# A change to a kernel

A Trainium2 kernel in Tile. Each change is traced through the code before it is run; then its result is given, and at the end why.

## The inputs

From the reference program:

~~~python
D_MODEL = 1024
BATCH = 1
SEQ = 512
DEPTH = 2
CTX_LEN = 256
GRID_W = 64
N_MIXERS = 2
EXPAND = 2
D_INNER = EXPAND * D_MODEL
MLSTM_HEADS = 4
MLSTM_HEAD_DIM = D_INNER // MLSTM_HEADS
CHUNK = 64
CONV_K = 3
FOURIER_GROUPS = 8
FOURIER_GROUP_DIM = D_INNER // FOURIER_GROUPS
N_MLSTM_LAYERS = (DEPTH + 1) // 2
N_FOURIER_LAYERS = DEPTH // 2
LAST_MLSTM = ((DEPTH - 1) // N_MIXERS) * N_MIXERS
EPS = 1e-6
kernel_name = "mlstm_fourier_hybrid_dit_prefix"
H = MLSTM_HEADS
DH = MLSTM_HEAD_DIM
_drawn_inputs = setup_inputs
def setup_inputs(seed: int = 0) -> dict:
    key = jax.random.key(seed)
    ks = jax.random.split(key, 24)
    nA, nB, E = N_MLSTM_LAYERS, N_FOURIER_LAYERS, D_INNER
    nrm = jax.random.normal
    return {
        "x": nrm(ks[0], (BATCH, SEQ, D_MODEL), jnp.float32),
        "c": nrm(ks[1], (BATCH, D_MODEL), jnp.float32),
        "ctx": nrm(ks[2], (BATCH, CTX_LEN, D_MODEL), jnp.float32),
        "c_ctx": nrm(ks[3], (D_MODEL,), jnp.float32),
        "norm_g": 1.0 + 0.1 * nrm(ks[4], (DEPTH, D_MODEL), jnp.float32),
        "w_ada": nrm(ks[5], (DEPTH, D_MODEL, 3 * D_MODEL), jnp.float32) * D_MODEL ** -0.5,
        "b_ada": 0.02 * nrm(ks[6], (DEPTH, 3 * D_MODEL), jnp.float32),
        "m_w_in": nrm(ks[7], (nA, D_MODEL, 3 * E), jnp.float32) * D_MODEL ** -0.5,
        "m_conv_w": nrm(ks[8], (nA, CONV_K, CONV_K, 1, E), jnp.float32) / CONV_K,
        "m_conv_b": 0.02 * nrm(ks[9], (nA, E), jnp.float32),
        "m_w_q": nrm(ks[10], (nA, H, DH, DH), jnp.float32) * DH ** -0.5,
        "m_w_k": nrm(ks[11], (nA, H, DH, DH), jnp.float32) * DH ** -0.5,
        "m_w_if": nrm(ks[12], (nA, 2, 3, E, 2 * H), jnp.float32) * (3 * E) ** -0.5,
        "m_b_i": 0.1 * nrm(ks[13], (nA, 2, H), jnp.float32),
        "m_b_f": jnp.linspace(3.0, 6.0, H, dtype=jnp.float32) + 0.1 * nrm(ks[14], (nA, 2, H), jnp.float32),
        "m_ln_w": 1.0 + 0.1 * nrm(ks[15], (nA, E), jnp.float32),
        "m_skip": 1.0 + 0.1 * nrm(ks[16], (nA, E), jnp.float32),
        "m_w_out": nrm(ks[17], (nA, E, D_MODEL), jnp.float32) * E ** -0.5,
        "f_w_in": nrm(ks[18], (nB, D_MODEL, 2 * E), jnp.float32) * D_MODEL ** -0.5,
        "f_w_out": nrm(ks[19], (nB, E, D_MODEL), jnp.float32) * E ** -0.5,
        "norm_f": 1.0 + 0.1 * nrm(ks[20], (D_MODEL,), jnp.float32),
    }
def setup_inputs(seed=0):
    import zlib
    import numpy as np
    out = dict(_drawn_inputs(seed))
    spreads = {}
    factors = {'m_conv_b': 3.11, 'm_b_i': 25.484}
    for name, (base, spread) in spreads.items():
        noise = np.random.default_rng([zlib.crc32(name.encode()), seed]).standard_normal(out[name].shape)
        drawn = base * np.exp(spread * noise) if base else spread * noise
        out[name] = __import__('jax').numpy.asarray(drawn.astype(out[name].dtype))
    for name, factor in factors.items():
        out[name] = (out[name] * factor).astype(out[name].dtype)
    return out
~~~

## The kernel

This version passes the check below. Parts that the changes do not touch are left out, as marked.

~~~python
from contextlib import ExitStack
import numpy as np
import concourse.bass as bass
import concourse.tile as tile
from concourse import mybir
from concourse._compat import with_exitstack
F32 = mybir.dt.float32
F32R = mybir.dt.float32r
AF = mybir.ActivationFunctionType
ALU = mybir.AluOpType
PSUM = bass.MemoryType.PSUM
DRAM = bass.MemoryType.DRAM
P = 128
D = 1024
KD = D // P
NL = 512
NCX = 256
NT = NL + NCX
E = 2048
CT = E // P
H = 4
DH = E // H
GRID_W = 64
GROUPS = 8
GD = E // GROUPS
EPS = 1e-6
NEG = -1e30
ADA_BUFS = 4
C_ID, C_SRG, C_SLI, C_SLF, C_S2, C_MF, C_MR, C_END = 0, 128, 144, 208, 272, 274, 402, 530
def shape_constants():
    c = np.zeros((P, C_END), np.float64)
    c[:, C_ID:C_ID + P] = np.eye(P)
# ... lines 33 to 52 left out
def hybrid_kernel(ctx: ExitStack, tc: tile.TileContext, I, out, dbg=None):
    nc = tc.nc
    te, ve, sc, gp, sy = nc.tensor, nc.vector, nc.scalar, nc.gpsimd, nc.sync
    dbg = dbg or {}
    def pool(name, side=None, space=None, stack=ctx):
        kw = dict(name=name, bufs=1, reuse_waits="tile")
        if side:
            kw["side"] = side
        if space is not None:
            kw["space"] = space
        return stack.enter_context(tc.tile_pool(**kw))
    def f32(ap):
        return ap.bitcast(F32)
    def mm3(ps, lh, ll, rh, rl, start, stop):
        te.matmul(ps, lhsT=lh, rhs=rh, start=start, stop=False)
        te.matmul(ps, lhsT=lh, rhs=rl, start=False, stop=False)
        te.matmul(ps, lhsT=ll, rhs=rh, start=False, stop=stop)
    def split(src, hi, lo, he=None, le=None):
        (sc.copy if he is None else he.tensor_copy)(out=hi, in_=src)
        (le or gp).tensor_tensor(out=lo, in0=src, in1=f32(hi), op=ALU.subtract)
    const = pool("const")
    dram = pool("dram", space=DRAM)
    psum = pool("psum", space=PSUM)
    def ps(tag, bufs, cols=512):
        return psum.tile([P, cols], F32, tag=tag, bufs=bufs, name=tag)
    mm = lambda cols=512: ps("mm", 4, cols)
    tp = lambda cols=512: ps("tp", 2, cols)
    v_d = dram.tile([NT, E], F32, name="v_d")
    xh_d = dram.tile([CT, P, NT], F32, name="xh_d")
    m_d = dram.tile([H, DH, DH], F32, name="m_d")
    g1_d = dram.tile([CT, P, NL], F32, name="g1_d")
    g2_d = dram.tile([CT, P, NL], F32, name="g2_d")
    kap_d = dram.tile([2 * H, NT], F32, name="kap_d")
    cst = const.tile([P, C_END], F32, name="cst")
    sy.dma_start(out=cst, in_=I["cst"])
    ident = cst[:, C_ID:C_ID + P]
    def tr(out_, in_):
        n = in_.shape[0]
        te.transpose(out_, in_=in_, identity=ident[0:n, 0:n])
    ones = const.tile([P, P], F32, name="ones")
    gp.memset(ones, 1.0)
    nhalf = const.tile([P, 1], F32, name="nhalf")
    gp.memset(nhalf, -0.5)
    def rstd_of(dst, src, scale):
        n = src.shape[-1]
        ve.tensor_scalar(out=dst, in0=src, scalar1=scale, scalar2=EPS, op0=ALU.mult, op1=ALU.add)
        gp.tensor_tensor(out=dst, in0=dst, in1=nhalf.broadcast_to([P, n]), op=ALU.pow)
    k2_st = ExitStack()
    K2 = pool("K2", "left", stack=k2_st)
    fold = K2.tile([P, CT, 32], F32, name="fold")
    gp.memset(fold, 0.0)
    wif = K2.tile([P, 3, CT, 32], F32, name="wif")
    gp.memset(wif, 0.0)
    acol = const.tile([P, 2, KD, 2], F32, name="acol")
    a1col = const.tile([P, 2, KD], F32, name="a1col")
    silT = const.tile([P, KD, 32], F32, name="silT")
    gp.memset(silT, 0.0)
    pcol = const.tile([P, 272], F32, name="pcol")
    g0b = const.tile([P, D], F32, name="g0b")
    g1b = const.tile([P, D], F32, name="g1b")
# ... lines 113 to 115 left out
    hhi = [hTp.tile([P, NL], F32R, name=f"hhi{k}") for k in range(KD)]
    hlo = [hTp.tile([P, NL], F32R, name=f"hlo{k}") for k in range(KD)]
    chi = [hCp.tile([P, NCX], F32R, name=f"chi{k}") for k in range(KD)]
    clo = [hCp.tile([P, NCX], F32R, name=f"clo{k}") for k in range(KD)]
    a1_st, a2_st = ExitStack(), ExitStack()
    A1 = pool("A1", "right", stack=a1_st)
    A2 = pool("A2", "left", stack=a2_st)
    def load_q(h):
        w = {}
        for nm in "qk":
            w[nm] = []
            for t in range(4):
                w[nm].append(A1.tile([P, DH], F32, tag=f"w{nm}", bufs=8, name=f"w{nm}"))
                sy.dma_start(out=w[nm][t], in_=I[f"m_w_{nm}"][0, h, t * P:(t + 1) * P, :])
        return w
    wqk = {0: load_q(0)}
    prow = A2.tile([P, P], F32, name="prow")
    prow2 = A2.tile([P, P], F32, name="prow2")
    prow3 = A2.tile([P, P], F32, name="prow3")
    r128 = lambda ap: ap.rearrange("(t p) -> t p", p=P)
    for r0, n, src in (
        (0, 8, r128(I["c"][0])), (8, 8, r128(I["c_ctx"])),
# ... lines 138 to 145 left out
    adaw = lambda: A2.tile([P, D], F32, tag="adaw", bufs=ADA_BUFS, name="adaw")
    wrow = adaw()
    sy.dma_start(out=wrow[0:96, :], in_=I["m_w_if"].rearrange("o r t (c e) g -> (o r t c) (e g)", e=P))
    wqk[1] = load_q(1)
    xs = [A2.tile([P, D], F32, name=f"xs{i}") for i in range(6)]
    for i in range(2):
        sy.dma_start(out=xs[i], in_=I["ctx"][0, i * P:(i + 1) * P, :])
    for i in range(4):
        sy.dma_start(out=xs[2 + i], in_=I["x"][0, i * P:(i + 1) * P, :])
    def ada_load(half):
        w = []
        for k in range(KD):
            w.append(adaw())
            sy.dma_start(out=w[k], in_=I["w_ada"][0, k * P:(k + 1) * P, half * D:(half + 1) * D])
        return w
    NG, BA, CB, LW, SK, CW = 16, 32, 80, 96, 112, 128
    def params():
        pp = tp()
        tr(pp[:, 0:P], prow)
        tr(pp[:, P:2 * P], prow2)
        tr(pp[:, 2 * P:2 * P + 16], prow3[0:16, :])
        ve.tensor_copy(out=pcol, in_=pp[:, 0:272])
        sg_c = A2.tile([P, 16], F32, name="sg_c")
        sc.activation(out=sg_c, in_=pcol[:, 0:16], func=AF.Sigmoid)
        ve.tensor_tensor(out=silT[:, :, 0:2], in0=pcol[:, 0:16].rearrange("p (w k) -> p k w", w=2),
                         in1=sg_c.rearrange("p (w k) -> p k w", w=2), op=ALU.mult)
    def gate_weights():
        wrow_v = wrow[0:96, :].rearrange("c (e g) -> c e g", g=8)
        for b in range(2):
            pw = ps("gt", 2)
            for g in range(4):
                tr(pw[:, 96 * g:96 * g + 96], wrow_v[:, :, 4 * b + g])
            for r in range(2):
                ve.tensor_copy(
                    out=wif.rearrange("p t c j -> p (t c) j")[:, :, 8 * r + 4 * b:8 * r + 4 * b + 4],
                    in_=pw[:, 0:384].rearrange("p (g rc) -> p rc g", g=4)[:, 48 * r:48 * r + 48, :])
        gp.tensor_scalar(out=wif[:, 1], in0=wif[:, 1], scalar1=DH ** -0.5, scalar2=None, op0=ALU.mult)
    def token_norms():
        ss = A2.tile([P, 6], F32, name="ss")
        rs = A2.tile([P, 6], F32, name="rs")
        for i in range(6):
            junk = A2.tile([P, D], mybir.dt.bfloat16, tag="junk", name="junk")
            sc.activation(out=junk, in_=xs[i], func=AF.Square, accum_out=ss[:, i:i + 1])
        rstd_of(rs, ss, 1.0 / D)
        for i in range(6):
            ve.tensor_scalar(out=xs[i], in0=xs[i], scalar1=rs[:, i:i + 1], scalar2=None, op0=ALU.mult)
    def ada_half(half, w):
        pr = [ps("gt", 2) for _ in range(2)]
        for k in range(KD):
            g = k % 4
            for j in range(2):
                te.matmul(pr[j][32 * g:32 * g + 32, :], lhsT=silT[:, k, :], rhs=w[k][:, 512 * j:512 * j + 512],
                          start=(k < 4), stop=(k >= 4), skip_group_check=True)
            if k == 3:
                yield
        rows = A2.tile([P, D], F32, name="rows")
        for j in range(2):
            sc.copy(out=rows[:, 512 * j:512 * j + 512], in_=pr[j])
        dps = ps("gt", 2)
        for t in range(KD):
            te.matmul(dps[:, 2 * t:2 * t + 2], lhsT=rows[:, P * t:P * t + P], rhs=cst[:, C_S2:C_S2 + 2], start=True, stop=True)
        ve.tensor_tensor(out=acol[:, half], in0=dps[:, 0:16].rearrange("p (k w) -> p k w", w=2), op=ALU.add,
                         in1=pcol[:, BA + 8 * half:BA + 8 * half + 8].unsqueeze(2).broadcast_to([P, KD, 2]))
        if half == 1:
            ve.scalar_tensor_tensor(out=acol[:, 1], in0=acol[:, 1], scalar=1.0, op0=ALU.add, op1=ALU.mult,
                                    in1=pcol[:, NG:NG + 8].unsqueeze(2).broadcast_to([P, KD, 2]))
        yield
    def h_tile(k):
        pl, pc = ps("gt", 2), ps("gt", 2)
        for i in range(2):
            tr(pc[:, i * P:(i + 1) * P], xs[i][:, k * P:(k + 1) * P])
        for i in range(4):
            tr(pl[:, i * P:(i + 1) * P], xs[2 + i][:, k * P:(k + 1) * P])
        raw = A2.tile([P, NT], F32, tag="hraw", bufs=2, name="hraw")
        sc.activation(out=raw[:, 0:NCX], in_=pc[:, 0:NCX], func=AF.Identity,
                      scale=acol[:, 1, k, 1:2], bias=acol[:, 0, k, 1:2])
        sc.activation(out=raw[:, NCX:], in_=pl, func=AF.Identity,
                      scale=acol[:, 1, k, 0:1], bias=acol[:, 0, k, 0:1])
        split(raw[:, 0:NCX], chi[k], clo[k], ve, ve)
        split(raw[:, NCX:], hhi[k], hlo[k], ve, ve)
    def m_head(h):
        w = wqk[h]
        pm = [mm() for _ in range(4)]
        raws, T = {"q": [], "k": []}, {}
        def turn(et):
            for nm in "qk":
                raw = A1.tile([P, DH], F32, tag=f"w{nm}T", bufs=4, name=f"w{nm}T")
                hi = A1.tile([P, DH], F32R, tag=f"w{nm}Th", bufs=3, name=f"w{nm}Th")
                lo = A1.tile([P, DH], F32R, tag=f"w{nm}Tl", bufs=3, name=f"w{nm}Tl")
                pt = tp()
                for dt in range(4):
                    tr(pt[:, dt * P:(dt + 1) * P], w[nm][dt][:, et * P:(et + 1) * P])
                sc.copy(out=raw, in_=pt)
                split(raw, hi, lo, ve, gp)
                raws[nm].append(raw)
                T[nm, et] = (hi, lo)
        def product(et):
            q, k = T["q", et], T["k", et]
            for dt in range(4):
                c = slice(dt * P, (dt + 1) * P)
                mm3(pm[dt], q[0][:, c], q[1][:, c], k[0], k[1], et == 0, et == 3)
        turn(0)
        yield
        for et in range(1, 4):
            turn(et)
            product(et - 1)
            yield
        product(3)
        for dt in range(4):
            mst = A1.tile([P, DH], F32, tag="mst", bufs=2, name="mst")
            sc.activation(out=mst, in_=pm[dt], func=AF.Copy, scale=DH ** -0.5)
            sc.dma_start(out=m_d[h, dt * P:(dt + 1) * P, :], in_=mst)
        fp = ps("gt", 2)
        for i, nm in enumerate("qk"):
            for et in range(4):
                te.matmul(fp[32 * et:32 * et + 32, :], lhsT=wif[:, i, 4 * h + et, :], rhs=raws[nm][et],
                          start=(i == 0), stop=(i == 1), skip_group_check=True)
        fsb = A1.tile([P, DH], F32, name="fsb")
        sc.copy(out=fsb, in_=fp)
        fc = ps("gt", 2)
        for dt in range(4):
            te.matmul(fc[:, 16 * dt:16 * dt + 16], lhsT=fsb[:, dt * P:(dt + 1) * P],
                      rhs=cst[:, C_SRG:C_SRG + 16], start=True, stop=True)
        ve.tensor_copy(out=fold[:, 4 * h:4 * h + 4, 0:16], in_=fc[:, 0:64].rearrange("p (t j) -> p t j", j=16))
        yield
    g = m_head(0)
    next(g)
    params()
    next(g)
    gate_weights()
    for _ in g:
        pass
    token_norms()
    aw = ada_load(0)
    wqk[2] = load_q(2)
    g, a = m_head(1), ada_half(0, aw)
    for _ in range(3):
        next(g)
    next(a)
    for _ in g:
        pass
    next(a)
    aw = ada_load(1)
    wqk[3] = load_q(3)
    g, a = m_head(2), ada_half(1, aw)
    for _ in range(2):
        next(g)
    next(a)
    for _ in range(2):
        next(g)
    next(a)
    for _ in g:
        pass
    g = m_head(3)
    next(g)
    for q in range(4):
        h_tile(2 * q)
        h_tile(2 * q + 1)
        if q < 3:
            next(g)
    a2_st.close()
    b1_st, b2_st, b3_st = ExitStack(), ExitStack(), ExitStack()
    WP = pool("WP", "left", stack=b1_st)
    def wchunk(src, c0, even_odd=False):
        raw = WP.tile([P, KD, 256], F32, tag="wraw", bufs=2, name="wraw")
        hi = WP.tile([P, KD, 256], F32R, tag="whi", bufs=2, name="whi")
        lo = WP.tile([P, KD, 256], F32R, tag="wlo", bufs=2, name="wlo")
        sy.dma_start(out=raw, in_=src[:, c0:c0 + 256].rearrange("(k p) c -> p k c", p=P))
        for q in range(2):
            if even_odd:
                split(raw[:, :, q::2], hi[:, :, P * q:P * q + P], lo[:, :, P * q:P * q + P])
            else:
                split(raw[:, 4 * q:4 * q + 4], hi[:, 4 * q:4 * q + 4], lo[:, 4 * q:4 * q + 4])
        return hi, lo
    w_in = I["m_w_in"][0]
    w_first = wchunk(w_in, 0)
    for _ in g:
        pass
    a1_st.close()
    BT = pool("BT", "right", stack=b2_st)
    BZ = pool("BZ", "left", stack=b3_st)
    gl, gc = ps("gt", 2), ps("gt", 2)
    xh_of = {}
    def xm_pair(u):
        hi, lo = wchunk(w_in, 256 * u) if u else w_first
        vst = BT.tile([P, 6, 256], F32, tag="vst", bufs=1, name="vst")
        xmT, xh = [], []
        for q in range(2):
            ct = 2 * u + q
            pl, pc = mm(), mm()
            for k in range(KD):
                lh, ll = hi[:, k, q * P:(q + 1) * P], lo[:, k, q * P:(q + 1) * P]
                st, sp = k == 0, k == KD - 1
                te.matmul(pl, lhsT=lh, rhs=hhi[k], start=st, stop=False)
                te.matmul(pc[:, 0:NCX], lhsT=lh, rhs=chi[k], start=st, stop=False)
                te.matmul(pl, lhsT=lh, rhs=hlo[k], start=False, stop=False)
                te.matmul(pc[:, 0:NCX], lhsT=lh, rhs=clo[k], start=False, stop=False)
                te.matmul(pl, lhsT=ll, rhs=hhi[k], start=False, stop=sp)
                te.matmul(pc[:, 0:NCX], lhsT=ll, rhs=chi[k], start=False, stop=sp)
            xm = BT.tile([P, NT], F32, tag="xm", bufs=3, name="xm")
            sc.copy(out=xm[:, NCX:], in_=pl)
            sc.copy(out=xm[:, 0:NCX], in_=pc[:, 0:NCX])
            xmT.append(xm)
            acc = BT.tile([P, NT], F32, tag="acc", bufs=2, name="acc")
            tap = lambda t: pcol[:, CW + 16 * t + ct:CW + 16 * t + ct + 1]
            ve.tensor_scalar(out=acc, in0=xm, scalar1=tap(4), scalar2=pcol[:, CB + ct:CB + ct + 1],
                             op0=ALU.mult, op1=ALU.add)
            xg = xm[:, NCX:].rearrange("p (r c) -> p r c", c=GRID_W)
            ag = acc[:, NCX:].rearrange("p (r c) -> p r c", c=GRID_W)
            R = NL // GRID_W
            for dx in (-1, 1):
                o0, o1 = max(0, -dx), NCX - max(0, dx)
                ve.scalar_tensor_tensor(out=acc[:, o0:o1], in0=xm[:, o0 + dx:o1 + dx], scalar=tap(4 + dx),
                                        in1=acc[:, o0:o1], op0=ALU.mult, op1=ALU.add)
            for dy in (-1, 0, 1):
                for dx in (-1, 0, 1):
                    if dy == 0 and dx == 0:
                        continue
                    r0, r1 = max(0, -dy), R - max(0, dy)
                    o0, o1 = max(0, -dx), GRID_W - max(0, dx)
                    ve.scalar_tensor_tensor(
                        out=ag[:, r0:r1, o0:o1], in0=xg[:, r0 + dy:r1 + dy, o0 + dx:o1 + dx],
                        scalar=tap(4 + 3 * dy + dx), in1=ag[:, r0:r1, o0:o1], op0=ALU.mult, op1=ALU.add)
            sg = BT.tile([P, NT], F32, tag="sg", bufs=1, name="sg")
            sc.activation(out=sg, in_=acc, func=AF.Sigmoid)
            x_ = BZ.tile([P, NT], F32, tag="xh", bufs=5, name="xh")
            ve.tensor_tensor(out=x_, in0=acc, in1=sg, op=ALU.mult)
            sc.dma_start(out=xh_d[ct], in_=x_)
            xh.append(x_)
            xh_of[ct] = x_
        return u, xmT, xh, vst
    def xm_finish(u, xmT, xh, vst):
        for dst, c0, n in ((gl, NCX, NL), (gc, 0, NCX)):
            for g in range(4):
                ct = 2 * u + g // 2
                lhs = fold[:, ct, :] if g % 2 == 0 else wif[:, 2, ct, :]
                rhs = (xh if g % 2 == 0 else xmT)[g // 2]
                te.matmul(dst[32 * g:32 * g + 32, 0:n], lhsT=lhs, rhs=rhs[:, c0:c0 + n],
                          start=(u == 0), stop=(u == 7), skip_group_check=True)
        for t in range(3):
            pv = tp()
            for i in range(2):
                for q in range(2):
                    tr(pv[:, 256 * i + P * q:256 * i + P * q + P], xmT[q][:, (2 * t + i) * P:(2 * t + i + 1) * P])
            sc.copy(out=vst[:, 2 * t:2 * t + 2, :], in_=pv.rearrange("p (i c) -> p i c", i=2))
        sc.dma_start(out=v_d[:, 256 * u:256 * u + 256].rearrange("(t p) c -> p t c", p=P), in_=vst)
    def oz_pair(u):
        ohi, olo = wchunk(w_in, E + 256 * u)
        zhi, zlo = wchunk(w_in, 2 * E + 256 * u)
        for q in range(2):
            ct = 2 * u + q
            po = mm()
            for k in range(KD):
                mm3(po, ohi[:, k, q * P:(q + 1) * P], olo[:, k, q * P:(q + 1) * P],
                    hhi[k], hlo[k], k == 0, k == KD - 1)
            so = BZ.tile([P, NL], F32, tag="so", bufs=2, name="so")
            sc.activation(out=so, in_=po, func=AF.Sigmoid)
            pz = mm()
            for k in range(KD):
                mm3(pz, zhi[:, k, q * P:(q + 1) * P], zlo[:, k, q * P:(q + 1) * P],
                    hhi[k], hlo[k], k == 0, k == KD - 1)
            sz = BZ.tile([P, NL], F32, tag="sz", bufs=2, name="sz")
            sc.activation(out=sz, in_=pz, func=AF.Sigmoid)
            ve.tensor_tensor(out=sz, in0=pz, in1=sz, op=ALU.mult)
            g1 = BZ.tile([P, NL], F32, tag="g1", bufs=2, name="g1")
            g2 = BZ.tile([P, NL], F32, tag="g2", bufs=2, name="g2")
            ve.scalar_tensor_tensor(out=g1, in0=so, scalar=pcol[:, LW + ct:LW + ct + 1], in1=sz, op0=ALU.mult, op1=ALU.mult)
            ve.scalar_tensor_tensor(out=g2, in0=xh_of.pop(ct)[:, NCX:], scalar=pcol[:, SK + ct:SK + ct + 1], in1=sz,
                                    op0=ALU.mult, op1=ALU.mult)
            sc.dma_start(out=g1_d[ct], in_=g1)
            sc.dma_start(out=g2_d[ct], in_=g2)
    ada_jobs = ((0, 2 * D, g0b), (1, 0, 0), (1, D, 1), (1, 2 * D, g1b))
    ada_acc = [None]
    ada_i = 0
    def ada_step(i):
        j, k = divmod(i, KD)
        layer, c0, dst = ada_jobs[j]
        w = BT.tile([P, D], F32, tag="adw", bufs=2, name="adw")
        sy.dma_start(out=w, in_=I["w_ada"][layer, k * P:(k + 1) * P, c0:c0 + D])
        s_ = silT[:, k, 0:1]
        if k == 0:
            ada_acc[0] = BT.tile([P, D], F32, tag="adacc", bufs=1, name="adacc")
            ve.tensor_scalar(out=ada_acc[0], in0=w, scalar1=s_, scalar2=None, op0=ALU.mult)
        else:
            ve.scalar_tensor_tensor(out=ada_acc[0], in0=w, scalar=s_, in1=ada_acc[0], op0=ALU.mult, op1=ALU.add)
        if k < KD - 1:
            return
        acc = ada_acc[0]
        if dst in (0, 1):
            pa = tp()
            for t in range(KD):
                te.matmul(pa[:, 2 * t:2 * t + 2], lhsT=acc[:, t * P:(t + 1) * P], rhs=ones[:, 0:2], start=True, stop=True)
            ve.tensor_tensor(out=a1col[:, dst], in0=pa[:, 0:16].rearrange("p (k w) -> p k w", w=2)[:, :, 0],
                             in1=pcol[:, BA + 24 + 8 * dst:BA + 32 + 8 * dst], op=ALU.add)
            if dst == 1:
                ve.scalar_tensor_tensor(out=a1col[:, 1], in0=a1col[:, 1], scalar=1.0, in1=pcol[:, NG + 8:NG + 16],
                                        op0=ALU.add, op1=ALU.mult)
            return
        sy.dma_start(out=dst, in_=I["b_ada"][layer, 2 * D:3 * D].partition_broadcast(P))
        for q in range(2):
            pg = tp()
            te.matmul(pg, lhsT=ones, rhs=acc[:, 512 * q:512 * q + 512], start=True, stop=True)
            ve.tensor_tensor(out=dst[:, 512 * q:512 * q + 512], in0=pg, in1=dst[:, 512 * q:512 * q + 512], op=ALU.add)
    for u in range(7):
        fin = xm_pair(u)
        if u:
            oz_pair(u - 1)
        xm_finish(*fin)
        for i in range(5 if u < 4 else 4):
            ada_step(ada_i)
            ada_i += 1
    fin = xm_pair(7)
    oz_pair(6)
    xm_finish(*fin)
    gsb = K2.tile([P, NT], F32, name="gsb")
    ve.tensor_copy(out=gsb[:, 0:NCX], in_=gc[:, 0:NCX])
    sc.copy(out=gsb[:, NCX:], in_=gl)
    b2_st.close()
    hC_st.close()
    c2_st = ExitStack()
    AE = pool("AE", "right", stack=c2_st)
    c1_st = ExitStack()
    GA = pool("GA", "right", stack=c1_st)
    NR = 64
    bif = GA.tile([NR, 2], F32, name="bif")
    gp.memset(bif, 0.0)
    for r in range(2):
        for j, nm in enumerate(("m_b_i", "m_b_f")):
            sy.dma_start(out=bif[32 * r:32 * r + H, j:j + 1], in_=I[nm][0, r, :].unsqueeze(1))
    msk = GA.tile([NR, NT], F32, name="msk")
    gp.memset(msk, 1.0)
    gp.memset(msk.rearrange("p (c j) -> p c j", j=P)[:, :, 0:1], 0.0)
    li = GA.tile([NR, NT], F32, name="li")
    lf = GA.tile([NR, NT], F32, name="lf")
    for j, (dst, c0) in enumerate(((li, C_SLI), (lf, C_SLF))):
        for a, n in ((0, NCX), (NCX, NL)):
            pg = mm()
            te.matmul(pg[0:NR, 0:n], lhsT=cst[:, c0:c0 + NR], rhs=gsb[:, a:a + n], start=True, stop=True)
            ve.tensor_scalar(out=dst[0:32, a:a + n], in0=pg[0:32, 0:n], scalar1=bif[0:32, j:j + 1], scalar2=None, op0=ALU.add)
            ve.tensor_scalar(out=dst[32:64, a:a + n], in0=pg[32:64, 0:n][:, ::-1], scalar1=bif[32:64, j:j + 1], scalar2=None,
                             op0=ALU.add)
    ab = GA.tile([NR, NT], F32, tag="abk", name="ab")
    sc.activation(out=ab, in_=lf, func=AF.Abs)
    sc.activation(out=ab, in_=ab, func=AF.Exp, scale=-1.0)
    sc.activation(out=ab, in_=ab, func=AF.Ln, bias=1.0)
    ve.scalar_tensor_tensor(out=lf, in0=lf, scalar=0.0, in1=ab, op0=ALU.min, op1=ALU.subtract)
    m = GA.tile([NR, NT], F32, name="m")
    ve.tensor_tensor_scan(out=m, data0=lf, data1=li, initial=0.0, op0=ALU.add, op1=ALU.max)
    bl = GA.tile([NR, NT], F32, name="bl")
    ve.tensor_tensor_scan(out=bl, data0=msk, data1=lf, initial=0.0, op0=ALU.mult, op1=ALU.add)
    kap = GA.tile([NR, NT], F32, tag="abk", name="kap")
    ve.tensor_tensor(out=kap[0:32], in0=li[0:32], in1=bl[0:32], op=ALU.subtract)
    for a, b in ((0, NCX), (NCX, NT)):
        ve.tensor_tensor(out=kap[32:64, a:b], in0=li[32:64, a:b][:, ::-1], in1=bl[32:64, a:b][:, ::-1], op=ALU.subtract)
    for r in range(2):
        sy.dma_start(out=kap_d[H * r:H * r + H, :], in_=kap[32 * r:32 * r + H, :])
    base = GA.tile([NR, NL], F32, name="base")
    mN = GA.tile([NR, NL], F32, name="mN")
    ve.tensor_tensor(out=base[0:32], in0=bl[0:32, NCX:], in1=m[0:32, NCX:], op=ALU.subtract)
    ve.tensor_tensor(out=base[32:64], in0=bl[32:64, NCX:][:, ::-1], in1=m[32:64, NCX:][:, ::-1], op=ALU.subtract)
    ve.tensor_copy(out=mN[0:32], in_=m[0:32, NCX:])
    ve.tensor_copy(out=mN[32:64], in_=m[32:64, NCX:][:, ::-1])
    bt = bl.rearrange("p (c j) -> p c j", j=P)[:, :, P - 1]
    Rs = GA.tile([NR, 4, 6], F32, name="Rs")
    gp.memset(Rs, 0.0)
    ve.tensor_copy(out=Rs[:, 0, 1:2], in_=bt[:, 1:2])
    ve.tensor_tensor(out=Rs[:, 0, 0:1], in0=bt[:, 0:1], in1=bt[:, 1:2], op=ALU.add)
    for d in range(1, 4):
        ve.tensor_tensor(out=Rs[:, d, 0:d + 2], in0=Rs[:, d - 1, 0:d + 2],
                         in1=bt[:, d + 1:d + 2].broadcast_to([NR, d + 2]), op=ALU.add)
    RN = GA.tile([NR, 4, 6], F32, name="RN")
    ve.tensor_copy(out=RN[0:32], in_=Rs[0:32])
    ve.tensor_copy(out=RN[32:64, :, 0:2], in_=Rs[32:64, ::-1, 1::-1])
    ve.tensor_copy(out=RN[32:64, :, 2:6], in_=Rs[32:64, ::-1, 5:1:-1])
    bcol = const.tile([P, 24, 2 * H], F32, name="bcol")
    em = const.tile([P, 4, 2 * H], F32, name="em")
    bcv = bcol.rearrange("p (c b) (r h) -> p c b r h", c=6, r=2)
    for c in range(6):
        bt_c = GA.tile([NR, 4, P], F32, tag="bt_c", bufs=2, name="bt_c")
        ve.tensor_tensor(out=bt_c, in0=base.rearrange("p (b j) -> p b j", j=P),
                         in1=RN[:, :, c:c + 1].broadcast_to([NR, 4, P]), op=ALU.add)
        pb = tp()
        for b in range(4):
            tr(pb[:, NR * b:NR * b + NR], bt_c[:, b, :])
        pbv = pb[:, 0:256].rearrange("p (b r x) -> p b r x", b=4, r=2)
        for r in range(2):
            sc.copy(out=bcv[:, c, :, r], in_=pbv[:, :, r, 0:H])
    pe_ = tp()
    for b in range(4):
        tr(pe_[:, NR * b:NR * b + NR], mN[:, b * P:(b + 1) * P])
    pev = pe_[:, 0:256].rearrange("p (b r x) -> p b r x", b=4, r=2)
    emv = em.rearrange("p b (r h) -> p b r h", r=2)
    for r in range(2):
        sc.activation(out=emv[:, :, r], in_=pev[:, :, r, 0:H], func=AF.Exp, scale=-1.0)
    c1_st.close()
    oz_pair(7)
    b3_st.close()
    b1_st.close()
    hT_st.close()
    k2_st.close()
    y_st, c4_st = ExitStack(), ExitStack()
    YP = pool("YP", "left", stack=y_st)
    AT = pool("AT", "left", stack=c4_st)
    yh = []
    for h in range(H):
        xhh, xhl, th, tl, vhi, vlo = [], [], [], [], [], []
        for k in range(4):
            st = AE.tile([P, NT], F32, tag="st", bufs=3, name="st")
            sy.dma_start(out=st, in_=xh_d[4 * h + k])
            a = AE.tile([P, NT], F32R, tag="xhh", bufs=4, name="xhh")
            b = AE.tile([P, NT], F32R, tag="xhl", bufs=4, name="xhl")
            split(st, a, b)
            xhh.append(a)
            xhl.append(b)
        for dt in range(4):
            st = AE.tile([P, 4, P], F32, tag="ms", bufs=2, name="ms")
            sy.dma_start(out=st, in_=m_d[h].rearrange("(k p) c -> p k c", p=P)[:, :, dt * P:(dt + 1) * P])
            a = AE.tile([P, 4, P], F32R, tag="mh", bufs=2, name="mh")
            b = AE.tile([P, 4, P], F32R, tag="ml", bufs=2, name="ml")
            split(st, a, b, ve)
            pt = mm()
            for k in range(4):
                mm3(pt, a[:, k], b[:, k], xhh[k][:, NCX:], xhl[k][:, NCX:], k == 0, k == 3)
            a = AT.tile([P, NL], F32R, tag="th", bufs=4, name="th")
            b = AT.tile([P, NL], F32R, tag="tl", bufs=4, name="tl")
            split(pt, a, b, None, ve)
            th.append(a)
            tl.append(b)
        kb = AT.tile([P, 2, NT], F32, tag="kb", bufs=1, name="kb")
        kd = AT.tile([P, 2, NL], F32, tag="kd", bufs=1, name="kd")
        for r in range(2):
            sy.dma_start(out=kb[:, r], in_=kap_d[H * r + h, :].partition_broadcast(P))
            mk = cst[:, (C_MF, C_MR)[r]:(C_MF, C_MR)[r] + P].unsqueeze(1).broadcast_to([P, 4, P])
            gp.tensor_tensor(out=kd[:, r].rearrange("p (b s) -> p b s", s=P),
                             in0=kb[:, r, NCX:].rearrange("p (b s) -> p b s", s=P), in1=mk, op=ALU.add)
        for t in range(6):
            st = AE.tile([P, DH], F32, tag="st", bufs=3, name="sv")
            sy.dma_start(out=st, in_=v_d[t * P:(t + 1) * P, h * DH:(h + 1) * DH])
            a = AT.tile([P, DH], F32R, tag="vh", bufs=7, name="vh")
            b = AT.tile([P, DH], F32R, tag="vl", bufs=7, name="vl")
            split(st, a, b)
            vhi.append(a)
            vlo.append(b)
        y = YP.tile([P, 4, NL], F32, name=f"y{h}")
        yh.append(y)
        def scores(b):
            sl, sx = mm(), mm()
            for k in range(4):
                lh, ll = th[k][:, b * P:(b + 1) * P], tl[k][:, b * P:(b + 1) * P]
                st, sp = k == 0, k == 3
                for dst, c0, n in ((sl, NCX, NL), (sx, 0, NCX)):
                    mm3(dst[:, 0:n], lh, ll, xhh[k][:, c0:c0 + n], xhl[k][:, c0:c0 + n], st, sp)
            w = [AT.tile([P, NT], F32, tag=f"w{r}", bufs=2, name=f"w{r}") for r in range(2)]
            for r in range(2):
                for c in range(6):
                    if c >= 2 and (c - 2 > b if r == 0 else c - 2 < b):
                        continue
                    src = kd[:, r, b * P:(b + 1) * P] if c - 2 == b else kb[:, r, c * P:(c + 1) * P]
                    sc.activation(out=w[r][:, c * P:(c + 1) * P], in_=src, func=AF.Exp, bias=bcv[:, c, b, r, h:h + 1])
            lat = ((NCX, NCX + P * (b + 1)), (NCX + P * b, NT))
            den = AT.tile([P, 4], F32, tag="den", bufs=2, name="den")
            for r in range(2):
# ... lines 608 to 616 left out
            p_ = AT.tile([P, NT], F32, tag="p", bufs=2, name="p")
            rf, rr = den[:, 0:1], den[:, 1:2]
            e = lat[0][1]
            ve.tensor_scalar(out=p_[:, 0:e], in0=w[0][:, 0:e], scalar1=rf, scalar2=None, op0=ALU.mult)
            for a0, a1 in ((0, NCX), (e - P, e)):
                ve.scalar_tensor_tensor(out=p_[:, a0:a1], in0=w[1][:, a0:a1], scalar=rr, in1=p_[:, a0:a1],
                                        op0=ALU.mult, op1=ALU.add)
            if e < NT:
                ve.tensor_scalar(out=p_[:, e:], in0=w[1][:, e:], scalar1=rr, scalar2=None, op0=ALU.mult)
            return p_
        def values(b, p_):
            ph = AT.tile([P, 6, P], F32R, tag="ph", bufs=2, name="ph")
            pl = AT.tile([P, 6, P], F32R, tag="pl", bufs=2, name="pl")
            for t0, t1 in ((0, 2), (2, 6)):
                pt = tp()
                for t in range(t0, t1):
                    tr(pt[:, (t - t0) * P:(t - t0 + 1) * P], p_[:, t * P:(t + 1) * P])
                split(pt[:, 0:(t1 - t0) * P], ph[:, t0:t1].rearrange("p t q -> p (t q)"),
                      pl[:, t0:t1].rearrange("p t q -> p (t q)"), None, ve)
            po = ps("gt", 2)
            for t in range(6):
                mm3(po, ph[:, t], pl[:, t], vhi[t], vlo[t], t == 0, t == 5)
            st = AT.tile([P, 6], F32, tag="bst", bufs=2, name="bst")
            ag = AT.tile([P, 4], F32, tag="bag", bufs=2, name="bag")
# ... lines 641 to 644 left out
            hn = AT.tile([P, DH], F32, tag="hn", bufs=2, name="hn")
            sc.activation(out=hn, in_=po, func=AF.Identity, scale=ag[:, 2:3], bias=ag[:, 3:4])
            gg = [AT.tile([P, 4, P], F32, tag=f"gg{i}", bufs=2, name=f"gg{i}") for i in range(2)]
            for i, src in enumerate((g1_d, g2_d)):
                sy.dma_start(out=gg[i], in_=src[4 * h:4 * h + 4, :, b * P:(b + 1) * P].rearrange("c p n -> p c n"))
            pt = tp()
            for c in range(4):
                tr(pt[:, c * P:(c + 1) * P], hn[:, c * P:(c + 1) * P])
            yb = y[:, :, b * P:(b + 1) * P]
            ve.tensor_tensor(out=yb, in0=pt.rearrange("p (c n) -> p c n", c=4), in1=gg[0], op=ALU.mult)
# ... lines 655 to 669 left out
    x1 = [X1.tile([P, D], F32, name=f"x1_{n}") for n in range(4)]
    def out_proj(pl, ysrc, w, gate, res):
        hi, lo = [], []
        for k in range(CT):
            hi.append(pl.tile([P, NL], F32R, name=f"yhi{k}"))
            lo.append(pl.tile([P, NL], F32R, name=f"ylo{k}"))
        for half in range(2):
            cs = slice(512 * half, 512 * half + 512)
            acc = [mm() for _ in range(4)] if half == 0 else [tp(), tp(), ps("gt", 2), ps("gt", 2)]
            for k in range(CT):
                if half == 0:
                    split(ysrc(k), hi[k], lo[k], None, ve)
                raw = pl.tile([P, 512], F32, tag="woraw", bufs=4, name="woraw")
                sy.dma_start(out=raw, in_=w[k * P:(k + 1) * P, cs])
                wh = pl.tile([P, 512], F32R, tag="woh", bufs=3, name="woh")
                wl = pl.tile([P, 512], F32R, tag="wol", bufs=3, name="wol")
# ... lines 686 to 688 left out
            for n in range(4):
                t = pl.tile([P, 512], F32, tag="wot", bufs=2, name="wot")
# ... lines 691 to 693 left out
    MO = pool("MO", "right", stack=d1_st)
# ... lines 695 to 704 left out
    def token_rstd(pl, src, dst):
        for n in range(4):
            junk = pl.tile([P, D], F32, tag="junk", name="junk")
            sc.activation(out=junk, in_=src[n], func=AF.Square, accum_out=dst[:, n:n + 1])
            rstd_of(dst[:, n:n + 1], dst[:, n:n + 1], 1.0 / D)
    fh_st, fn_st = ExitStack(), ExitStack()
    FH = pool("FH", "left", stack=fh_st)
    FN = pool("FN", "right", stack=fn_st)
    cd = FH.tile([P, 2, 2, P], F32, name="cd")
    sy.dma_start(out=cd, in_=I["cdft"])
    cdh = FH.tile([P, 2, 2, P], F32R, name="cdh")
    cdl = FH.tile([P, 2, 2, P], F32R, name="cdl")
    split(cd, cdh, cdl)
    tbh = FN.tile([P, 4, NL], F32R, name="tbh")
    tbl = FN.tile([P, 4, NL], F32R, name="tbl")
    for n in range(4):
        st = FN.tile([P, NL], F32, tag="tbs", bufs=2, name="tbs")
        sy.dma_start(out=st, in_=I["pos"][:, n])
        split(st, tbh[:, n], tbl[:, n])
    rs1 = FN.tile([P, 4], F32, name="rs1")
    token_rstd(FN, x1, rs1)
    xn, xnh, xnl = [], [], []
    for n in range(4):
        a = FN.tile([P, D], F32, name=f"xn{n}")
        ve.tensor_scalar(out=a, in0=x1[n], scalar1=rs1[:, n:n + 1], scalar2=None, op0=ALU.mult)
        b = FN.tile([P, D], F32R, name=f"xnh{n}")
        c = FN.tile([P, D], F32R, name=f"xnl{n}")
# ... lines 732 to 735 left out
    shs = FH.tile([P, KD], F32, name="shs")
    ve.tensor_scalar(out=shs, in0=a1col[:, 0], scalar1=float(np.sqrt(NL)), scalar2=None, op0=ALU.mult)
    Hh, Hl, Zh, Zl = [], [], [], []
    for k in range(KD):
# ... lines 740 to 742 left out
        raw = FN.tile([P, NL], F32, tag="hr", bufs=2, name="hr")
        sc.activation(out=raw, in_=ph, func=AF.Copy, scale=a1col[:, 1, k:k + 1])
        ve.tensor_tensor(out=raw[:, 0:1], in0=raw[:, 0:1], in1=shs[:, k:k + 1], op=ALU.add)
        a, b = FH.tile([P, NL], F32R, name=f"Hh{k}"), FH.tile([P, NL], F32R, name=f"Hl{k}")
# ... lines 747 to 749 left out
    for k in range(KD):
        pt = tp()
        for n in range(4):
            tr(pt[:, n * P:(n + 1) * P], xn[n][:, k * P:(k + 1) * P])
        raw = FN.tile([P, NL], F32, tag="hr", bufs=2, name="hr")
        sc.activation(out=raw, in_=pt, func=AF.Identity, scale=a1col[:, 1, k:k + 1], bias=a1col[:, 0, k:k + 1])
        a, b = FH.tile([P, NL], F32R, name=f"Zh{k}"), FH.tile([P, NL], F32R, name=f"Zl{k}")
# ... lines 757 to 761 left out
    WP = pool("FWP", "left", stack=fw_st)
    fy_st = ExitStack()
    FY = pool("FY", "right", stack=fy_st)
    yz = [FY.tile([P, NL], F32, name=f"yz{k}") for k in range(CT)]
    w_f = I["f_w_in"][0]
    for g in range(GROUPS):
        uh, ul = wchunk(w_f, GD * g, True)
        Uh, Ul = [], []
        for q in range(2):
# ... lines 771 to 773 left out
            a = WP.tile([P, NL], F32R, tag="Uh", bufs=2, name="Uh")
            b = WP.tile([P, NL], F32R, tag="Ul", bufs=2, name="Ul")
# ... lines 776 to 778 left out
        pcs = ps("gt", 2), ps("gt", 2)
# ... lines 780 to 783 left out
        oc = WP.tile([P, 257], F32, tag="oc", bufs=2, name="oc")
        os_ = WP.tile([P, 255], F32, tag="os", bufs=2, name="os")
        sc.copy(out=oc, in_=pcs[1][:, 0:257])
        sc.copy(out=os_, in_=pss[1][:, 1:256])
        ys = []
        for q, op in ((0, ALU.add), (1, ALU.subtract)):
            pc_ = WP.tile([P, 257], F32, tag="pc", bufs=2, name="pc")
            ps_ = WP.tile([P, 257], F32, tag="psn", bufs=2, name="psn")
# ... lines 792 to 794 left out
            y_ = WP.tile([P, NL], F32, tag=f"y{q}", bufs=1, name=f"y{q}")
# ... lines 796 to 799 left out
        for q in range(2):
# ... lines 801 to 803 left out
            sz = WP.tile([P, NL], F32, tag="sz", bufs=2, name="sz")
# ... lines 805 to 809 left out
    FO = pool("FO", "left")
    w_fo = I["f_w_out"][0]
    out_proj(FO, lambda k: yz[k], w_fo, g1b, x1)
    nfb = FO.tile([P, D], F32, name="nfb")
    sy.dma_start(out=nfb, in_=I["norm_f"].partition_broadcast(P))
    rs2 = FO.tile([P, 4], F32, name="rs2")
    token_rstd(FO, x1, rs2)
    for n in range(4):
        o_ = FO.tile([P, D], F32, tag="o", bufs=2, name="o")
        ve.scalar_tensor_tensor(out=o_, in0=x1[n], scalar=rs2[:, n:n + 1], in1=nfb, op0=ALU.mult, op1=ALU.mult)
        sy.dma_start(out=out[0, n * P:(n + 1) * P, :], in_=o_)
    fy_st.close()
_INS = ["x", "c", "ctx", "c_ctx", "norm_g", "w_ada", "b_ada", "m_w_in", "m_conv_w", "m_conv_b", "m_w_q", "m_w_k",
        "m_w_if", "m_b_i", "m_b_f", "m_ln_w", "m_skip", "m_w_out", "f_w_in", "f_w_out", "norm_f"]
_OUT_SHAPE = (1, NL, D)
def kernel(**inputs):
# ... lines 826 to 831 left out
    for n, a in given.items():
        arrays[f"in_{n}_dram"] = a
        aps[n] = nc.dram_tensor(f"in_{n}_dram", a.shape, mybir.dt.from_np(a.dtype), kind="ExternalInput").ap()
    out = nc.dram_tensor("out_0_dram", _OUT_SHAPE, F32, kind="ExternalOutput").ap()
# ... lines 836 to 840 left out
~~~

## The check

Each version is built for the chip and then run in the instruction-level simulator with its race detector on. The run must end, and the outputs must be finite and agree with the reference within bounds. A version can fail by a data race, a semaphore race, a deadlock, NaN or inf, wrong values, a read of memory that it has not written, or a refusal by the build. The simulator fills memory that was never written with NaN and refuses most reads of bytes that still belong to an earlier tile. Tile gives a tile its slot at its first write; tiles of one tag take their slots in the order in which the code first writes them, while other ready work may be reordered; a deadlock over slots is found when the kernel is built.

## Change 1, to the kernel above

~~~diff
--- before.py
+++ after.py
@@ -198,7 +198,7 @@
                           start=(k < 4), stop=(k >= 4), skip_group_check=True)
             if k == 3:
                 yield
-        rows = A2.tile([P, D], F32, name="rows")
+        rows = adaw()
         for j in range(2):
             sc.copy(out=rows[:, 512 * j:512 * j + 512], in_=pr[j])
         dps = ps("gt", 2)
@@ -223,86 +223,88 @@
                       scale=acol[:, 1, k, 0:1], bias=acol[:, 0, k, 0:1])
         split(raw[:, 0:NCX], chi[k], clo[k], ve, ve)
         split(raw[:, NCX:], hhi[k], hlo[k], ve, ve)
-    def m_head(h):
-        w = wqk[h]
-        pm = [mm() for _ in range(4)]
-        raws, T = {"q": [], "k": []}, {}
-        def turn(et):
-            for nm in "qk":
-                raw = A1.tile([P, DH], F32, tag=f"w{nm}T", bufs=4, name=f"w{nm}T")
-                hi = A1.tile([P, DH], F32R, tag=f"w{nm}Th", bufs=3, name=f"w{nm}Th")
-                lo = A1.tile([P, DH], F32R, tag=f"w{nm}Tl", bufs=3, name=f"w{nm}Tl")
-                pt = tp()
-                for dt in range(4):
-                    tr(pt[:, dt * P:(dt + 1) * P], w[nm][dt][:, et * P:(et + 1) * P])
-                sc.copy(out=raw, in_=pt)
-                split(raw, hi, lo, ve, gp)
-                raws[nm].append(raw)
-                T[nm, et] = (hi, lo)
-        def product(et):
-            q, k = T["q", et], T["k", et]
+    T, raws, pm = {}, {}, {}
+    def turn(h, et):
+        for nm in "qk":
+            raw = A1.tile([P, DH], F32, tag=f"w{nm}T", bufs=5, name=f"w{nm}T")
+            hi = A1.tile([P, DH], F32R, tag=f"w{nm}Th", bufs=3, name=f"w{nm}Th")
+            lo = A1.tile([P, DH], F32R, tag=f"w{nm}Tl", bufs=3, name=f"w{nm}Tl")
+            pt = tp()
             for dt in range(4):
-                c = slice(dt * P, (dt + 1) * P)
-                mm3(pm[dt], q[0][:, c], q[1][:, c], k[0], k[1], et == 0, et == 3)
-        turn(0)
-        yield
-        for et in range(1, 4):
-            turn(et)
-            product(et - 1)
-            yield
-        product(3)
+                tr(pt[:, dt * P:(dt + 1) * P], wqk[h][nm][dt][:, et * P:(et + 1) * P])
+            sc.copy(out=raw, in_=pt)
+            split(raw, hi, lo, ve, gp if nm == "q" else ve)
+            raws[h, nm, et] = raw
+            T[h, nm, et] = (hi, lo)
+    def product(h, et):
+        if et == 0:
+            pm[h] = [mm() for _ in range(4)]
+        q, k = T.pop((h, "q", et)), T.pop((h, "k", et))
         for dt in range(4):
-            mst = A1.tile([P, DH], F32, tag="mst", bufs=2, name="mst")
-            sc.activation(out=mst, in_=pm[dt], func=AF.Copy, scale=DH ** -0.5)
-            sc.dma_start(out=m_d[h, dt * P:(dt + 1) * P, :], in_=mst)
+            c = slice(dt * P, (dt + 1) * P)
+            mm3(pm[h][dt], q[0][:, c], q[1][:, c], k[0], k[1], et == 0, et == 3)
+        if et == 3:
+            for dt in range(4):
+                mst = A1.tile([P, DH], F32, tag="mst", bufs=2, name="mst")
+                sc.activation(out=mst, in_=pm[h][dt], func=AF.Copy, scale=DH ** -0.5)
+                sc.dma_start(out=m_d[h, dt * P:(dt + 1) * P, :], in_=mst)
+    def fold_sum(h):
         fp = ps("gt", 2)
         for i, nm in enumerate("qk"):
             for et in range(4):
-                te.matmul(fp[32 * et:32 * et + 32, :], lhsT=wif[:, i, 4 * h + et, :], rhs=raws[nm][et],
+                te.matmul(fp[32 * et:32 * et + 32, :], lhsT=wif[:, i, 4 * h + et, :], rhs=raws[h, nm, et],
                           start=(i == 0), stop=(i == 1), skip_group_check=True)
         fsb = A1.tile([P, DH], F32, name="fsb")
-        sc.copy(out=fsb, in_=fp)
+        ve.tensor_copy(out=fsb, in_=fp)
+        return fsb
+    def fold_turn(h, fsb):
         fc = ps("gt", 2)
         for dt in range(4):
             te.matmul(fc[:, 16 * dt:16 * dt + 16], lhsT=fsb[:, dt * P:(dt + 1) * P],
                       rhs=cst[:, C_SRG:C_SRG + 16], start=True, stop=True)
         ve.tensor_copy(out=fold[:, 4 * h:4 * h + 4, 0:16], in_=fc[:, 0:64].rearrange("p (t j) -> p t j", j=16))
+    def m_steps():
+        steps = [(h, et) for h in range(H) for et in range(4)]
+        turn(0, 0)
+        f = None
+        for i, (h, et) in enumerate(steps):
+            if i + 1 < len(steps):
+                turn(*steps[i + 1])
+            if et == 0 and h:
+                f = fold_sum(h - 1)
+            product(h, et)
+            if et == 0 and h:
+                fold_turn(h - 1, f)
+            yield
+        fold_turn(H - 1, fold_sum(H - 1))
         yield
-    g = m_head(0)
-    next(g)
+    steps = m_steps()
+    go = lambda n: [next(steps) for _ in range(n)]
+    go(1)
     params()
-    next(g)
+    token_norms()
+    aw0 = ada_load(0)
+    go(1)
     gate_weights()
-    for _ in g:
-        pass
-    token_norms()
-    aw = ada_load(0)
+    go(3)
     wqk[2] = load_q(2)
-    g, a = m_head(1), ada_half(0, aw)
-    for _ in range(3):
-        next(g)
+    aw1 = ada_load(1)
+    go(1)
+    a = ada_half(0, aw0)
     next(a)
-    for _ in g:
-        pass
+    go(2)
     next(a)
-    aw = ada_load(1)
+    go(1)
     wqk[3] = load_q(3)
-    g, a = m_head(2), ada_half(1, aw)
-    for _ in range(2):
-        next(g)
+    a = ada_half(1, aw1)
     next(a)
-    for _ in range(2):
-        next(g)
+    go(2)
     next(a)
-    for _ in g:
-        pass
-    g = m_head(3)
-    next(g)
-    for q in range(4):
-        h_tile(2 * q)
-        h_tile(2 * q + 1)
-        if q < 3:
-            next(g)
+    go(1)
+    for k in range(KD):
+        h_tile(k)
+        if k % 2:
+            go(1)
     a2_st.close()
     b1_st, b2_st, b3_st = ExitStack(), ExitStack(), ExitStack()
     WP = pool("WP", "left", stack=b1_st)
@@ -319,7 +321,7 @@
         return hi, lo
     w_in = I["m_w_in"][0]
     w_first = wchunk(w_in, 0)
-    for _ in g:
+    for _ in steps:
         pass
     a1_st.close()
     BT = pool("BT", "right", stack=b2_st)
@@ -389,9 +391,8 @@
                     tr(pv[:, 256 * i + P * q:256 * i + P * q + P], xmT[q][:, (2 * t + i) * P:(2 * t + i + 1) * P])
             sc.copy(out=vst[:, 2 * t:2 * t + 2, :], in_=pv.rearrange("p (i c) -> p i c", i=2))
         sc.dma_start(out=v_d[:, 256 * u:256 * u + 256].rearrange("(t p) c -> p t c", p=P), in_=vst)
-    def oz_pair(u):
-        ohi, olo = wchunk(w_in, E + 256 * u)
-        zhi, zlo = wchunk(w_in, 2 * E + 256 * u)
+    def oz_pair(u, w=None):
+        (ohi, olo), (zhi, zlo) = w or (wchunk(w_in, E + 256 * u), wchunk(w_in, 2 * E + 256 * u))
         for q in range(2):
             ct = 2 * u + q
             po = mm()
@@ -457,6 +458,7 @@
     fin = xm_pair(7)
     oz_pair(6)
     xm_finish(*fin)
+    w_last = (wchunk(w_in, E + 256 * 7), wchunk(w_in, 2 * E + 256 * 7))
     gsb = K2.tile([P, NT], F32, name="gsb")
     ve.tensor_copy(out=gsb[:, 0:NCX], in_=gc[:, 0:NCX])
     sc.copy(out=gsb[:, NCX:], in_=gl)
@@ -538,7 +540,7 @@
     for r in range(2):
         sc.activation(out=emv[:, :, r], in_=pev[:, :, r, 0:H], func=AF.Exp, scale=-1.0)
     c1_st.close()
-    oz_pair(7)
+    oz_pair(7, w_last)
     b3_st.close()
     b1_st.close()
     hT_st.close()
~~~

### Trace

1. The hunks in order.
   - `rows` stops being its own A2 tile and becomes `adaw()`: tag "adaw", bufs `ADA_BUFS` = 4, `[P, D]` F32.
   - `m_head` becomes `turn`, `product`, `fold_sum`, `fold_turn` and `m_steps`. Tags wqT/wkT go from 4 to 5 bufs. The k split's low part moves to the vector engine, and `fsb` is copied there too. `pm` is allocated per head, tag "mm", 4.
   - The driver is rewritten: `token_norms` and `ada_load(0)` move up, and `ada_load(1)` now stands before `ada_half(0)`.
   - `for _ in steps` drains the generator.
   - `oz_pair` takes `w`; `w_last` is loaded after `xm_finish` of u=7 and passed to `oz_pair(7, w_last)`. Tags wraw, whi, wlo, 2 each.

2. Step count. `go` runs 1+1+3+1+2+1+2+1 = 12 steps, so indices 0 to 11. The `h_tile` loop runs 4 more (12 to 15), and the drain does the last fold. `turn(2,0)` falls in step 7, after `wqk[2] = load_q(2)`; `turn(3,0)` falls in step 11, after `wqk[3] = load_q(3)`. The names exist before they are read.

3. Raw tiles, 5 slots. Step 3 turns (1,0), the fifth raw. Step 4 first turns (1,1), the sixth, which needs the slot of raw (0,0). That slot is freed by `fold_sum(0)`, which the code writes later in step 4. Is that a cycle? The transposes of `turn(1,1)` need only tp slots, whose previous users were copied out in `turn(1,0)`. The scalar copy into the sixth raw then waits, while PE goes on to the matmuls of `fold_sum(0)`. Those read head 0's raws, `wif` (filled by `gate_weights` before `go(3)`) and a gt slot. None of these needs the waiting copy, and `fsb` itself is copied on the vector engine. The matmuls therefore finish and free the slot.

4. Split tiles and banks. hi/lo have 3 bufs; at `turn(h, et+1)` only (h, et) and the new one are live, with `T.pop` on use. `pm[h]` takes the 4 mm slots at et == 0; the previous head's four were copied to `mst` at et == 3, ahead in code. gt: each `fold_sum`/`fold_turn` pair uses one tile after another. Between the two parts of `ada_half(0)` run steps 6 and 7, and between those of `ada_half(1)` steps 9 and 10; neither span contains a fold (folds are in steps 4, 8 and 12). The two held `pr` tiles block nothing there.

5. The "adaw" tag, in code order of first writes: `wrow`; aw0[0..7]; aw1[0..7], because `aw1 = ada_load(1)` stands before `a = ada_half(0, aw0)`; then rows0 in the second part of `ada_half(0)`; then rows1. There are four slots:
   - wrow s0, aw0[0] s1, aw0[1] s2, aw0[2] s3.
   - aw0[3] takes s0 once `gate_weights` has read `wrow`.
   - aw0[4..7] follow the release of aw0[0..3], by the k = 0..3 matmuls of `ada_half(0)`, issued up to the first yield.

6. Is the load queue stuck before that? `load_q(2)` stands in the code behind aw0[7], and `turn(2,0)` is in step 7. The first part of `ada_half(0)` comes after step 5, before step 7, so its matmuls free four slots and aw0[4..7] land; `load_q(2)` needs only the slots head 0 left after `turn(0,3)` in step 2. This stretch runs.

7. The next stretch. The second part of `ada_half(0)` runs matmuls k = 4..7 and frees aw0[4..7], so aw1[0..3] fill all four slots. aw1[4] now needs aw1[0] to be released. The only reader of aw1[0] is the `te.matmul(... rhs=w[k]...)` of `ada_half(1)` at k = 0. Can that matmul run? It writes a new `pr` pair, tag gt, 2 slots, and both are held by half 0's `pr` until `sc.copy(out=rows[:, 512 * j:512 * j + 512], in_=pr[j])` has read them. Half 0's `dps` and the fold tiles of step 8 also come before it in gt order, and `dps` reads `rows`.

8. Can that copy run? It is the first write of rows0, so it needs an adaw slot, and rows0 stands after aw1[7] in the tag. aw1[4..7] must be given slots first, which needs aw1[0..3] released. The chain is:
   - rows0's first write waits for a slot behind aw1[7];
   - aw1[4..7] wait for the matmuls of `ada_half(1)` over aw1[0..3];
   - those matmuls wait for half 0's `pr` banks and for `dps`;
   - those wait for the copy into rows0.

   The circle closes on itself.

9. Could reordering open it? First writes of one tag keep code order, so rows0 cannot overtake aw1[4]. The gt tag keeps order likewise, so `ada_half(1)` cannot take banks ahead of half 0's `dps`. Even if the matmuls were moved forward, both gt slots still belong to half 0's `pr` tiles. The earlier layout had `rows` outside the tag, so the copy needed no adaw slot. `ADA_BUFS` is untouched at 4, while this order would need all 8 aw1 tiles to be placed before rows0 with no reader of them allowed to run.

10. Remaining places. `w_last`: `oz_pair(6)` is the last earlier user of both whi/wlo slots; its matmuls stand before the new loads, and no `wchunk` comes between these and `oz_pair(7, w_last)`, so two slots suffice. Space: A1 grows by two 2 KiB tiles, A2 shrinks by the 4 KiB `rows`, so A1 with A2 is unchanged. When WP (6 × 8 KiB = 48 KiB) replaces A2 (xs 24, adaw 16, hraw 6, junk 2, prow tiles 1.5, about 49.5 KiB), the sum is no larger. Operands: the new vector-engine copy reads one PSUM tensor (`fp`) and writes SBUF, which the Trainium skill's PSUM page permits. The k-side subtract reads two SBUF tensors that both start at partition 0, so no quadrant mismatch arises.

11. Weighing. The slot cycle of steps 7 to 9 is met on every schedule, since it rests on tag order, on four slots and on data dependence alone. It is found when the kernel is built, before any value is computed. No race, legality or space fault was found ahead of it. The left-out lines (including parts of `ada_step`, `kernel`, `out_proj`, `scores`, `shape_constants` and `values`) do not bear on this cycle. The forecast is a deadlock over the "adaw" slots.

Verdict before the run: it deadlocks (chance of passing: 3 in 100).

### Result

The version deadlocked.

~~~text
DeadlockException: Deadlock detected!
Tile wqT_658 (needed by I-666, InstTensorCopy from kernel.py::235) is waiting for a slot of tag 'wqT' (without tag= or offset=, a tile's tag is its name) of pool 'A1' (bufs=5); all of that tag's slots are held by wqT_380, wqT_426, wqT_513, wqT_557, wqT_591.
Tile wkT_669 (needed by I-677, InstTensorCopy from kernel.py::235) is waiting for a slot of tag 'wkT' (without tag= or offset=, a tile's tag is its name) of pool 'A1' (bufs=5); all of that tag's slots are held by wkT_391, wkT_437, wkT_524, wkT_568, wkT_602.
Tile tp_742 (needed by I-743, InstMatmult from kernel.py::91) is waiting for a slot of tag 'tp' (without tag= or offset=, a tile's tag is its name) of pool 'psum' (bufs=2); all of that tag's slots are held by tp_661, tp_672.
Tile adaw_505 (needed by I-506, InstDMACopy from kernel.py::159) is waiting for a slot of tag 'adaw' (without tag= or offset=, a tile's tag is its name) of pool 'A2' (bufs=4); all of that tag's slots are held by adaw_497, adaw_499, adaw_501, adaw_503.
If the tiles on a line above must be live at the same time, raise bufs= for their tag or give some of them another tag.
  line 838, in kernel: with tile.TileContext(nc) as tc:
~~~

## Trying a fix

Steps 7 to 9 found it: `adaw_505` is aw1[4]; `adaw_497` to `adaw_503` are aw1[0..3]. `wqT_658`/`wkT_669` are `turn(2,1)`, behind `fold_sum(1)`; `tp_742` is `turn(2,2)`. `rows` needs slots outside "adaw"; "hraw" supplies two without space or delayed `ada_load(1)`.

~~~diff
--- before.py
+++ after.py
@@ -199,10 +199,11 @@
             if k == 3:
                 yield
-        rows = adaw()
+        rows = [A2.tile([P, 512], F32, tag="hraw", bufs=2, name="rows") for _ in range(2)]
         for j in range(2):
-            sc.copy(out=rows[:, 512 * j:512 * j + 512], in_=pr[j])
+            sc.copy(out=rows[j], in_=pr[j])
         dps = ps("gt", 2)
         for t in range(KD):
-            te.matmul(dps[:, 2 * t:2 * t + 2], lhsT=rows[:, P * t:P * t + P], rhs=cst[:, C_S2:C_S2 + 2], start=True, stop=True)
+            te.matmul(dps[:, 2 * t:2 * t + 2], lhsT=rows[t // 4][:, P * (t % 4):P * (t % 4) + P],
+                      rhs=cst[:, C_S2:C_S2 + 2], start=True, stop=True)
         ve.tensor_tensor(out=acol[:, half], in0=dps[:, 0:16].rearrange("p (k w) -> p k w", w=2), op=ALU.add,
                          in1=pcol[:, BA + 8 * half:BA + 8 * half + 8].unsqueeze(2).broadcast_to([P, KD, 2]))
~~~

Both copies out of `pr` now get "hraw" slots, so `dps` and then `fold_sum(1)` run, and `ada_half(1)` frees aw1[0..3]. Each `ada_half` uses both slots, and `dps` releases them before the next half or `h_tile`. A 512-column tile fits the 768-column slot, so the trace's space totals stand. The remaining risk is a fault hidden behind the deadlock, in the later steps, in WP's space or around `w_last`; none is visible in the printed code. Chance of passing: 88 in 100.

The patched version passed the check.

The deadlock is gone, and the run passed with `ada_load(1)` still ahead of `ada_half(0)`; on a chip the patched version was not run. The patch cures the fault for the check and gives up only the sharing of "adaw" by `rows`: each `ada_half` uses the two "hraw" slots, which nothing else uses before `h_tile`, so the 4 KiB tile does not come back. No other printed tile needs the same mend.

## Why change 1 failed

The rule is that tiles of one tag get slots in code order of first write, so there is a deadlock when a tile can get its slot only after releases that themselves depend on that tile's write. The order is a stated property of Tile, and the build's message bears it out. Before the change `rows` had a tile of its own, and `ada_load(1)` came after half 0; either one kept half 0's copy out of `pr` from waiting behind aw1.

On a chip. The build stops while the instructions are being ordered, so no program exists and nothing reaches a chip.

The trace in hindsight. Steps 7 to 9 decided it and hold: aw1 fills the four slots, the readers of aw1[0] need "gt" banks, and the copy that empties them needs a slot behind aw1[7]. Step 6, that the first stretch runs, agrees with the message, whose held tiles belong to aw1 and not to aw0. Step 3 asked about raw slots for head 0 only; head 1's raws were held as a consequence of the blocked "gt" tag, which the trace did not follow. Step 11 lists `ada_step` among the functions with left-out lines although it is printed whole; nothing depends on that. The patched version keeps the lines of `w_last` and the space total of step 10, and it passed with both.

To carry over. When a scratch tile is moved into a tag shared with streamed loads, and a later batch of loads is moved ahead of it, list the tag's first writes in code order and ask whether the scratch tile's write must happen before the tiles ahead of it can be released. If it must, and the tag has too few slots to hold them and the scratch tile at once, the build deadlocks.
